# A change to a kernel

A Trainium2 kernel in raw Bass. Each change is traced through the code before it is run; then its result is given, and at the end why.

## The inputs

From the reference program:

~~~python
D_MODEL = 1024
BATCH = 1
SEQ = 256
DEPTH = 1
HG_HEADS = 8
HG_KEY_DIM = 128
HG_VAL_DIM = D_MODEL // HG_HEADS
HG_KEY = HG_HEADS * HG_KEY_DIM
HG_VAL = HG_HEADS * HG_VAL_DIM
HG_CHUNK = 64
SG_GROUPS = 8
SG_GROUP_DIM = 64
SG_WIDTH = SG_GROUPS * SG_GROUP_DIM
SG_CHUNK = 128
FFN_HIDDEN = ((8 * D_MODEL // 3 + 255) // 256) * 256
PLE_DIM = 256
EPS = 1e-6
IN_SPLITS = (HG_KEY, HG_KEY, HG_KEY, HG_VAL, HG_VAL, SG_WIDTH, SG_WIDTH, D_MODEL, D_MODEL)
N_IN = HG_KEY * 3 + HG_VAL * 2 + SG_WIDTH * 2 + D_MODEL * 2
DEPTH_2 = 2
N_MIXERS = 2
FOURIER_GROUPS = 4
FOURIER_GROUP_DIM = D_MODEL // FOURIER_GROUPS
RET_HEADS = 4
RET_QK_DIM = D_MODEL // RET_HEADS
RET_V_DIM = 2 * RET_QK_DIM
RET_CHUNK = 128
ROPE_BASE = 10000.0
D_FF = -(-8 * D_MODEL // (3 * 256)) * 256
_drawn_inputs = setup_inputs
def setup_inputs(seed=0):
    out = dict(first_inputs(seed))
    for name, value in second_inputs(seed + 1).items():
        if name != "x":
            out[name + "_2"] = value
    return out
def setup_inputs(seed=0):
    import zlib
    import numpy as np
    out = dict(_drawn_inputs(seed))
    spreads = {}
    factors = {'sg_b': 2.684,
     'sg_ln_b': 5.742,
     'b_ada_2': 6.359,
     'norm_mix_g_2': 8.0,
     'norm_ffn_g_2': 8.0,
     'final_norm_g_2': 2.824,
     'b_ada_final_2': 4.281}
    for name, (base, spread) in spreads.items():
        noise = np.random.default_rng([zlib.crc32(name.encode()), seed]).standard_normal(out[name].shape)
        drawn = base * np.exp(spread * noise) if base else spread * noise
        out[name] = __import__('jax').numpy.asarray(drawn.astype(out[name].dtype))
    for name, factor in factors.items():
        out[name] = (out[name] * factor).astype(out[name].dtype)
    return out
~~~

## The kernel

This version passes the check below. Parts that the changes do not touch are left out, as marked.

~~~python
from contextlib import ExitStack
import concourse.bass as bass
from concourse import mybir
F32 = mybir.dt.float32
F32R = mybir.dt.float32r
U8 = mybir.dt.uint8
ALU = mybir.AluOpType
ACT = mybir.ActivationFunctionType
AX = mybir.AxisListType
P = 128
S = 256
TT = S // P
D = 1024
KT = D // P
# ... lines 15 to 19 left out
RH = 4
RV = 512
# ... lines 22 to 34 stand in the diff
NW = 0
for _name, _n in STAGES:
    W0[_name] = NW
    NW += _n
FIRST = 2
ADA_FIRST = 1
BANKS = 4
# ... lines 42 to 48 stand in the diff
ADA_TICKS += [W0["rg"] + 5, W0["rg"] + 7] + [W0["ro"] + j for j in range(3)]
ADA_TICKS += ffn_adas("ffn2") + [W0["down2"] + j for j in (2, 4)]
assert len(ADA_TICKS) == NADA
ADA_AT = {w: a for a, w in enumerate(ADA_TICKS)}
# ... lines 53 to 63 left out
ORDER = stream_order()
# ... lines 65 to 67 left out
NCOL = 0
# ... lines 69 to 72 left out
def plan_psum():
    use, u = {}, 0
    for name, n in [("zu", 1), ("zv", 1), ("qa", 1), ("fa", 1), ("ba", 1), ("zi", 2), ("zg", 2),
                    ("qb", 1), ("fb", 1), ("bb", 1), ("ga", 2), ("gb", 2), ("wb", 2), ("wa", 2),
                    ("wout", 2), ("ffn0", GROUPS), ("down0", 2), ("pleg", 2),
# ... lines 78 to 80 left out
        u += n
    jobs, release, split, counts, splits, k = {}, [], {}, {}, 0, 0
# ... lines 83 to 89 stand in the diff
             ("norm3", 4, "norm"), ("h1", GROUPS, "split"), ("rows1", 2, "row_copied"),
             ("norm4", 4, "norm"), ("sc", 4, "sc_read"), ("rows2", 2, "row_copied"),
             ("av", 8, "av_read"), ("ty", 8, "split"), ("norm5", 4, "norm"),
             ("h2", GROUPS, "split"), ("rows3", 2, "row_copied"), ("rows4", 2, "row_copied"), ("rows5", 2, "row_copied")]
    for name, n, kind in table:
        jobs[name] = k
        for _ in range(n):
# ... lines 97 to 100 left out
            sem = {"norm": ("norm_read", "norm_act")[half], "split": "lo_done"}.get(kind, kind)
# ... lines 102 to 107 left out
    return use, jobs, release, split
USE, JOB, RELEASE, SPLIT = plan_psum()
# ... lines 110 to 118 stand in the diff
NRQ = 0
for _name, _n in [("norm0", 2), ("ln", 2), ("pva", 2), ("pvb", 2), ("mix", 4), ("ffn", 2),
                  ("norm2", 2), ("norm3", 2), ("norm4", 2), ("av", 8), ("norm5", 2), ("norm6", 2)]:
    RQ[_name] = NRQ
    NRQ += _n
SS = {q: n + 1 for n, q in enumerate(RQ[name] + t for name, k in [
    ("norm0", 2), ("mix", 4), ("ffn", 2), ("norm2", 2), ("norm3", 2), ("norm4", 2), ("norm5", 2), ("norm6", 2)]
    for t in range(k))}
def program(nc, stream, x, pT, cols, rows, sg_wT, masks, ident, dft, rot, decay, out):
    with ExitStack() as ctx:
        base = (nc.sbuf_base + 255) // 256 * 256
        def sb(name, kb, shape, dt=F32):
            return nc.alloc_sbuf_tensor_at(name, shape, dt, offset=int(base + kb * 1024))
        raw = sb("raw", 0, [P, RAW, 2048])
        w_hi = sb("w_hi", 24, [P, WS, 2048], F32R)
        w_lo = sb("w_lo", 56, [P, WS, 2048], F32R)
        ht = [sb("ht_hi", 96, [P, KT, S], F32R), sb("ht_lo", 104, [P, KT, S], F32R)]
# ... lines 136 to 139 left out
        ones_r = sb("ones", 172.5, [P, P], F32R)
        ones = ones_r[:].bitcast(F32)
        col = sb("col", 173, [P, NCOL])
# ... lines 143 to 154 left out
        zg = sb("zg", 185.25, [P, TT, D])
# ... lines 156 to 166 left out
        sq = sb("sq", 136, [P, HH, S])
        sk = sb("sk", 140, [P, HH, S])
        at = sb("at", 144, [P, 2, HH, S])
        u = sb("u", 152, [P, TT, 512])
        bt = [sb("bt_hi", 181.25, [P, TT, 512], F32R), sb("bt_lo", 152, [P, TT, 512], F32R)]
        mskf = sb("mskf", 88, [P, 8, P])
# ... lines 173 to 180 stand in the diff
        prod = sb("prod", 92, [P, 2, TT, 256])
        csr = sb("csr", 112, [P, 2, 768])
        cs = [sb("cs_hi", 185.25, [P, 2, 768], F32R), sb("cs_lo", 191.25, [P, 2, 768], F32R)]
        grow = [sb("grow0", 201.25, [P, D]), sb("grow1", 197.25, [P, D])]
        tt = [sb("tt_hi", 112, [P, TT, 4, 2 * HALF], F32R), sb("tt_lo", 134, [P, TT, 4, 2 * HALF], F32R)]
        qr = sb("qr", 112, [P, RH, 2, S])
# ... lines 187 to 189 left out
        ar_hi = sb("ar_hi", 144, [P, RH, 2, S], F32R)
        ar_lo = sb("ar_lo", 88, [P, RH, 2, S], F32R)
        yr = [sb("yr0", 120, [P, RH * RV]), sb("yr1", 88, [P, RH * RV])]
        gg = sb("gg", 185.25, [P, TT, RH * RV])
        dt = sb("dt", 88, [P, RH, 2, S])
# ... lines 195 to 201 stand in the diff
        tp = [ctx.enter_context(nc.psum_tensor(f"tp{i}", [P, 512], F32)) for i in range(BANKS)]
        warm = tp[BANKS - 1]
        sems = {}
        def sem(name):
            if name not in sems:
                sems[name] = ctx.enter_context(nc.semaphore(name))
# ... lines 208 to 214 stand in the diff
        half_ready = sem("half_ready")
        evac = [sem("evac0"), sem("evac1")]
        tp_done = sem("tp_done")
# ... lines 218 to 224 left out
        rstd_done = sem("rstd_done")
        xn_done = sem("xn_done")
        x_ready = sem("x_ready")
        x_in = [sem("x_in0"), sem("x_in1")]
        small_in = sem("small_in")
# ... lines 230 to 233 left out
        p_in = sem("p_in")
# ... lines 235 to 256 left out
        merged = sem("merged")
        silu_done = sem("silu_done")
        pt_hi = sem("pt_hi")
        pt_done = sem("pt_done")
# ... lines 261 to 271 left out
        ar_done = sem("ar_done")
        def colv(name, i, n=1):
# ... lines 274 to 297 stand in the diff
            for n, (t, a, b) in enumerate([(0, 0, D)] + [(1, a, b) for a, b in LAST]):
                sp.wait_ge(out_ready, n + 1)
                sp.dma_start(out[t, :, a:b], outb[:, t, a:b]).then_inc(out_done, 16)
            sp.wait_ge(out_done, 64)
        @block.gpsimd
        def _(pool):
            g = nc.gpsimd
            g.memset(ones[:], 1.0)
            g.memset(expo[:], -0.5).then_inc(consts, 1)
            pool.wait_ge(consts, 1)
            def rsqrt(q, n=1, w=1):
                for r in range(q, q + n):
# ... lines 310 to 320 stand in the diff
            rsqrt(RQ["ln"], 2)
            rsqrt(RQ["pva"], 2, 4)
            rsqrt(RQ["pvb"], 2, 4)
            pool.wait_ge(tp_done, JOB["ta"] + 4)
            pool.dma_start(prow[:].rearrange("p a b -> p (a b)"),
                           rows[2:4, :].rearrange("(o a) b -> o (a b)", o=1).to_broadcast([P, 2 * D])).then_inc(prow_in, 16)
# ... lines 327 to 334 stand in the diff
            pool.dma_start(csr[:], dft).then_inc(dft_in, 16)
            rsqrt(RQ["norm2"], 2)
            rsqrt(RQ["norm3"], 2)
            pool.wait_ge(tp_done, JOB["rows1"] + 2)
# ... lines 339 to 345 left out
        def _(pe):
            def passes(a, b):
                return [(a[1], b[0]), (a[0], b[0]), (a[0], b[1])]
            wsp = (w_hi, w_lo)
            def wait_chunk(w):
                pe.wait_ge(raw_done, pieces_done(AT_RAW["w", w]))
            def claim_pair(use):
                if use >= 2:
                    wait_evac(pe, use - 2)
            def claim(k):
                if k >= BANKS:
                    name, value = RELEASE[k - BANKS]
                    pe.wait_ge(sem(name), value)
            def wide_part(w, use, c, t):
# ... lines 360 to 364 left out
                if t == TT - 1:
                    mm.then_inc(w_used, 1)
# ... lines 367 to 375 left out
            def feat(w, use, c):
# ... lines 377 to 385 left out
                mm.then_inc(w_used, 1)
            def turned_head(w, use, norm, split):
                for c in range(4):
                    wait_chunk(w + c)
                    if c < 2:
                        wait_split(split, c + 1)
# ... lines 392 to 423 left out
            def outer_by_pieces(w, n, use, src, before, after):
                def part(c, t, a0, b0, dst, first=0):
# ... lines 426 to 463 left out
                for c in range(n - 4, n):
                    part(c, 1, 768, D, tp[BANKS - 1][:, 0:256], n - 4).then_inc(w_used, 1)
            def tiles(a):
                return lambda part, k, t: a[part][:, k, t * P:(t + 1) * P]
            def turn(k, srcs):
# ... lines 469 to 471 left out
                mm.then_inc(tp_done, 1)
# ... lines 473 to 481 left out
            def gate_rows(name, n_done, dg=dg):
                pe.wait_ge(dg_done, n_done)
                for half in range(2):
# ... lines 485 to 490 left out
                    mm.then_inc(tp_done, 1)
# ... lines 492 to 500 left out
            def down(name, jobs, after, last=False):
# ... lines 502 to 504 left out
                after = {(0, 1): lambda: hidden(name.replace("down", "ffn"), jobs, GROUPS - 1), **after}
                if not last:
# ... lines 507 to 527 stand in the diff
                    wide_chunk(W0[name] + lv, USE[name] + lv // 2, lv % 2)
                    pe.wait_ge(hg_staged, 8 * half + lv + 1)
                    if lv == 0:
                        pe.wait_ge(hg_sk0, half + 1)
                    for s in range(2):
# ... lines 533 to 537 left out
                        mm.then_inc(tp_done, 1)
            def across(half):
# ... lines 540 to 542 left out
                for s in range(2):
# ... lines 544 to 549 left out
                    mm.then_inc(tp_done, 1)
            def values(half):
                pe.wait_ge(sem("p_copied"), 16 * half + 16)
                pe.wait_ge(sem("off_copied"), 2 * half + 2)
                for t in range(TT):
# ... lines 555 to 561 left out
                    mm.then_inc(tp_done, 1)
            pe.wait_ge(consts, 1)
            for n in range(WARM):
                pe.matmul(warm[:, 384:512], ones[:], ones[:], start=(n == 0), stop=(n == WARM - 1))
            def first_tile(t, half, ready, n):
                pe.wait_ge(ready, n)
                turn(tile_job("norm0", t, half), [xn[:, t, (4 * half + k) * P:(4 * half + k + 1) * P] for k in range(4)])
# ... lines 569 to 605 stand in the diff
                    feat(W0[name] + c, USE[name], c)
                    if name == "ba" and c == 0:
                        pe.wait_ge(ln_done, 2)
                        pe.wait_ge(sgu_in, 48)
                        for t in range(TT):
# ... lines 611 to 615 left out
                            mm.then_inc(tp_done, 1)
            levels(0, "zi")
            for n, name in enumerate(("qb", "fb", "bb")):
# ... lines 619 to 626 left out
                if n == 0:
                    wait_evac(pe, USE["zi"] + 1)
# ... lines 629 to 631 left out
            outer(W0["wb"], 2, USE["wb"], lambda part, k, t: bt[part][:, t, k * P:(k + 1) * P],
                  after={(0, 0): lambda: across(1), (1, 0): lambda: values(1),
                         (0, 1): turn_tile("ta", zg, 0, a_out, 3)})
            outer(W0["wa"], 4, USE["wa"], tiles(gt),
                  before={(0, 0): lambda: wait_split("ta", 2), (0, 1): lambda: wait_split("ta", 4)},
                  after={(1, 0): turn_tile("ta", zg, 1, a_out, 4),
                         (0, 1): turn_tile("tm", ga, 0, merged, 1)})
            outer(W0["wout"], 4, USE["wout"], tiles(ht),
# ... lines 640 to 646 stand in the diff
                  before={(0, 0): lambda: wait_split("tx", 2), (0, 1): lambda: wait_split("tx", 4)},
                  after={(2, 0): turn_tile("tx", xres, 1, x_ready, 4),
                         (2, 1): turn_tile("norm2", xn, 0, xn_done, 5)})
            pe.wait_ge(cs_done, 1)
            def features(name, t, normed):
                for gr in range(4):
# ... lines 653 to 662 left out
                    mm.then_inc(tp_done, 1)
# ... lines 664 to 677 left out
            wait_evac(pe, USE["pleg"])
            wait_evac(pe, USE["pleg"] + 1)
            tokens("dft1", 0, (0, 1))
            turn_tile("norm2", xn, 1, xn_done, 6)()
# ... lines 682 to 685 left out
            outer(W0["fo"], 4, USE["fo"], tiles(ht),
                  before={(c, 0): lambda c=c: pe.wait_ge(mix_lo, max(c + 1, 2)) for c in range(4)},
                  after={(1, 1): turn_tile("norm3", xn, 0, xn_done, 7)})
# ... lines 689 to 731 left out
            outer(W0["ro"], 8, USE["ro"], tiles(gt),
                  before={(0, 0): lambda: wait_split("ty", 2), (2, 0): lambda: wait_split("ty", 4),
                          (4, 0): lambda: wait_split("ty", 6), (6, 0): lambda: wait_split("ty", 8)},
                  after={(0, 1): lambda: turn_head(RH - 1), (5, 1): turn_tile("norm5", xn, 0, xn_done, 11)})
# ... lines 736 to 739 left out
        def _(act):
            sc = nc.scalar
            def split_hi(w):
                if w >= NW:
                    return
                n = AT_RAW["w", w]
                wait_landed(act, n)
                if w >= WS:
                    at_least(act, w_used, w - WS + 1)
                sc.activation(w_hi[:, w % WS, :], raw[:, n % RAW, :], ACT.Copy).then_inc(hi_done, 1)
            def tick(w):
                split_hi(w + WS)
            def pair_ready(w):
                at_least(act, w_used, w + 1)
# ... lines 754 to 762 left out
            def norm_squares(q, t, n_x):
                act.wait_ge(x_ready, n_x) if n_x else act.wait_ge(x_in[t], 16)
                sc.activation(xn[:, t, :], xres[:, t, :], ACT.Square, accum_out=st[:, q, 0, 0:1]).then_inc(ss_done, 1)
# ... lines 766 to 796 left out
            def _four(a, k):
                act.wait_ge(tp_done, k + 1)
                return a.rearrange("p (k s) -> p k s", k=4)
            def stage_level(half, lv):
                if lv == 0:
                    if half:
                        act.wait_ge(tp_done, JOB["pa"] + 16)
                    act.wait_ge(evac[USE["qa" if half == 0 else "qb"] % 2], USE["qa" if half == 0 else "qb"] // 2 + 1)
                    sc.activation(sq[:], qf[:], ACT.Copy).then_inc(hg_staged, 1)
# ... lines 806 to 810 left out
                act.wait_ge(tp_done, JOB["pa" if half == 0 else "pb"] + 2 * lv)
# ... lines 812 to 814 left out
                sc.activation(v[5][:, :, 1, :], v[3][:, :, 1, :], ACT.Copy).then_inc(hg_staged, 1)
            def across(half):
                for s in range(2):
                    k = JOB["offa" if half == 0 else "offb"] + s
                    act.wait_ge(tp_done, k + 1)
                    if half:
                        act.wait_ge(tp_done, JOB["pva"] + 2)
                    sc.activation(at[:, s, :, (1 - s) * P:(2 - s) * P], tp[k % BANKS][:].rearrange("p (a b) -> p a b", a=HH),
                                  ACT.Copy).then_inc(sem("off_copied"), 1)
            def value_squares(half):
                for t in range(TT):
                    k = JOB["pva" if half == 0 else "pvb"] + t
                    act.wait_ge(tp_done, k + 1)
                    if half:
                        act.wait_ge(a_out, 2)
                    sc.activation(osq[:, t, :], tp[k % BANKS][:], ACT.Square).then_inc(pv_sq, 1)
# ... lines 831 to 833 left out
            def ffn(name, jobs):
                w, use = W0[name], USE[name]
                for j in range(GROUPS):
                    pair_ready(w + 2 * j + 1)
                    if j >= 2:
                        act.wait_ge(tp_done, JOB[jobs] + j - 1)
                    sc.activation(prod[:, j % 2, :, :], pair[(use + j) % 2][:, :, 0:256], ACT.Silu).then_inc(silu_done, 1)
# ... lines 841 to 844 left out
            def _two(a, k):
                act.wait_ge(tp_done, k + 1)
                return a.rearrange("p (a b) -> p a b", a=2)
            def gate_rows(name, row):
                for half in range(2):
                    k = JOB[name] + half
# ... lines 851 to 887 stand in the diff
                if half:
                    act.wait_ge(tp_done, JOB["offa"] + 2)
                    across(0)
                pair_ready(W0[q] + 1)
                as4 = "p a (b s) -> p (a b) s"
                sc.activation(qf[:], pair[USE[q] % 2][:].rearrange(as4, b=2), ACT.Silu).then_inc(evac[USE[q] % 2], 1)
                if half == 0:
                    act.wait_ge(crow_in, 16)
                    sc.activation(crow[:], crow[:], ACT.Silu).then_inc(ca_done, 1)
# ... lines 897 to 903 left out
                sc.activation(kf[:], pair[USE[f] % 2][:].rearrange(as4, b=2), ACT.Sigmoid, scale=-1.0).then_inc(evac[USE[f] % 2], 1)
# ... lines 905 to 911 left out
                sc.activation(kb[:], pair[USE[b] % 2][:].rearrange(as4, b=2), ACT.Sigmoid, scale=-1.0).then_inc(evac[USE[b] % 2], 1)
# ... lines 913 to 948 left out
            turned_tile("tm", ht, 0)
            tick(W0["wa"] + 1)
            tick(W0["wa"] + 2)
# ... lines 952 to 979 stand in the diff
            for c in range(GROUPS - 4):
# ... lines 981 to 983 left out
            post_squares(RQ["ffn"], 0, w + GROUPS - 1, USE["down0"], 4)
# ... lines 985 to 993 left out
            sc.activation(cs[0][:], csr[:], ACT.Copy).then_inc(cs_hi, 1)
            w = W0["pleg"] + 3
            def dft_his(name, t, groups):
                for gr in groups:
                    k = JOB[name] + gr
                    act.wait_ge(tp_done, k + 1)
                    hi(k, tt[0][:, t, gr, :], tp[k % BANKS][:, 0:2 * HALF])
            for t in range(TT):
# ... lines 1002 to 1005 left out
                sc.activation(gsig[:, t, :].rearrange("p (a b) -> p a b", a=2), pair[(USE["pleg"] + t) % 2][:],
                              ACT.Sigmoid).then_inc(evac[(USE["pleg"] + t) % 2], 1)
# ... lines 1008 to 1018 left out
            def mix_his(groups):
                for gr in groups:
                    act.wait_ge(mix_done, gr + 1)
                    sc.activation(ht[0][:, 2 * gr:2 * gr + 2, :], mixed(gr).rearrange("p (a b) -> p a b", a=2),
                                  ACT.Copy).then_inc(mix_hi, 1)
# ... lines 1024 to 1089 left out
        def _(dve):
# ... lines 1091 to 1096 left out
            def as_f32(a):
                return a.bitcast(F32)
            whi32 = as_f32(w_hi[:])
            ht32, gt32, tt32 = as_f32(ht[0][:]), as_f32(gt[0][:]), as_f32(tt[0][:])
            def split_lo(w):
                if w >= NW:
                    return
                n = AT_RAW["w", w]
                dve.wait_ge(hi_done, pieces_done(w))
                v.tensor_tensor(w_lo[:, w % WS, :], raw[:, n % RAW, :], whi32[:, w % WS, :],
                                ALU.subtract).then_inc(raw_done, 1)
# ... lines 1108 to 1115 left out
            def tick(w):
                split_lo(w + WS)
                if w in ADA_STATIC:
                    ada(ADA_STATIC[w])
# ... lines 1120 to 1124 left out
            def mean(q):
                dve.wait_ge(ss_done, SS[q])
                v.tensor_scalar(st[:, q, 1, 0:1], st[:, q, 0, 0:1], 1.0 / D, EPS, ALU.mult, ALU.add).then_inc(ms_done, 1)
            def mean_square(q):
                mean(q)
                dve.wait_ge(rstd_done, q + 1)
            def two(a):
                return a.rearrange("p (a b) -> p a b", a=2)
            def norm(q, t, before=None):
# ... lines 1134 to 1148 left out
            def norm_lo(name, t, half):
                k = tile_job(name, t, half)
                dve.wait_ge(t_hi, SPLIT[k] + 1)
                where = (slice(None), slice(4 * half, 4 * half + 4), slice(t * P, (t + 1) * P))
                v.tensor_tensor(ht[1][where], hb[:, k % 2, :].rearrange("p (k s) -> p k s", k=4), ht32[where],
                                ALU.subtract).then_inc(lo_done, 1)
# ... lines 1155 to 1248 left out
            def query_updates(half, lv):
                h = 1 << (lv - 1)
                nb = HH * S // (2 * h)
                qa, qc, fa, fc = [a[:].rearrange("p a (b two h) -> p (a b) two h", two=2, h=h) for a in (qf, qb, tf, tb)]
# ... lines 1253 to 1259 left out
            def key_updates(half, lv):
                h = 1 << (lv - 1)
                nb = HH * S // (2 * h)
                ka, kc, fa, fc = [a[:].rearrange("p a (b two h) -> p (a b) two h", two=2, h=h) for a in (kf, kb, tf, tb)]
# ... lines 1264 to 1267 left out
            def totals(half, lv):
                h = 1 << (lv - 1)
                fa, fc = [a[:].rearrange("p a (b two h) -> p (a b) two h", two=2, h=h) for a in (tf, tb)]
# ... lines 1271 to 1274 left out
            def take_scores(half, lv):
                for s in range(2):
                    k = JOB["pa" if half == 0 else "pb"] + 2 * lv + s
                    dve.wait_ge(tp_done, k + 1)
# ... lines 1279 to 1281 left out
                    v.copy_predicated(at[:, s, :, s * P:(s + 1) * P], msk[:, lv:lv + 1, :].to_broadcast([P, HH, P]),
                                      tp[k % BANKS][:].rearrange("p (a b) -> p a b", a=HH)).then_inc(sem("p_copied"), 1)
# ... lines 1284 to 1288 left out
            def head_outputs(half, t):
                q = RQ["pva" if half == 0 else "pvb"] + t
                k = JOB["pva" if half == 0 else "pvb"] + t
                dve.wait_ge(rstd_done, q + 1)
# ... lines 1293 to 1300 left out
            def lo_piece(w, q):
                part = slice(q * 512, (q + 1) * 512)
                dve.wait_ge(hi_done, PIECES * w + q + 1)
                v.tensor_tensor(w_lo[:, w, part], raw[:, w, part], whi32[:, w, part], ALU.subtract).then_inc(raw_done, 1)
            def first_norm(t, half, done):
                part = slice(half * 512, (half + 1) * 512)
                v.tensor_scalar(xn[:, t, part], xres[:, t, part], st[:, RQ["norm0"] + t, 2, 0:1], None,
                                ALU.mult).then_inc(done, 1)
            def first_scaled(half):
# ... lines 1310 to 1336 stand in the diff
            dve.wait_ge(lb_e, 2)
            link(v.reciprocal(lbt[:, 2, :], lbt[:, 1, :]))
# ... lines 1339 to 1345 stand in the diff
            for t in range(TT):
                link(v.bn_stats(bn[:, t, :], vg[:, t, :]))
                link(v.bn_aggr(mv[:, t, :], bn[:, t, :]))
                q = RQ["ln"] + t
                v.tensor_scalar(st[:, q, 1, 0:1], mv[:, t, 1:2], EPS, None, ALU.add).then_inc(ms_done, 1)
                dve.wait_ge(rstd_done, q + 1)
# ... lines 1352 to 1359 stand in the diff
                    dve.wait_ge(tp_done, k + 1)
                    v.tensor_tensor(vg[:, t, :].rearrange("p (a b) -> p a b", a=8), tp[k % BANKS][:].rearrange("p (a b) -> p a b", a=8),
# ... lines 1362 to 1384 left out
            for half in range(2):
                wait_evac(dve, USE["zg"] + half)
# ... lines 1387 to 1404 left out
            def merge(t):
                ready(USE["wa"], t, W0["wa"] + 3, 2)
                p = (USE["wa"] + t) % 2
                v.tensor_tensor(two(ga[:, t, :]), two(ga[:, t, :]), pair[p][:], ALU.mult).then_inc(evac[p], 1)
                wait_evac(dve, USE["wa"] + t)
                v.tensor_tensor(ga[:, t, :], ga[:, t, :], gb[:, t, :], ALU.add).then_inc(merged, 1)
# ... lines 1411 to 1421 left out
            turned_tile("tm", ht, ht32, 0)
# ... lines 1423 to 1427 left out
            turned_tile("tm", ht, ht32, 1)
            ada(ADA_AT[LATE_ADA])
            dve.wait_ge(prow_in, 16)
            w = W0["wout"]
            def scale_norm(q, t):
                dve.wait_ge(rstd_done, q + 1)
                v.tensor_scalar(xn[:, t, :], xres[:, t, :], st[:, q, 2, 0:1], None, ALU.mult).then_inc(xn_done, 1)
# ... lines 1435 to 1454 stand in the diff
            for c in range(GROUPS - 4):
                tick(w + c)
# ... lines 1457 to 1470 left out
            v.tensor_tensor(cs[1][:], csr[:], as_f32(cs[0][:]), ALU.subtract).then_inc(cs_done, 1)
            w = W0["pleg"] + 3
            def dft_los(name, t, groups):
                for gr in groups:
                    k = JOB[name] + gr
# ... lines 1476 to 1482 stand in the diff
                v.tensor_tensor(xres[:, t, :], xres[:, t, :], xn[:, t, :], ALU.add).then_inc(x_ready, 1)
                if t:
                    dft_los("dft1", 0, (1,))
                norm(RQ["norm2"] + t, t)
# ... lines 1487 to 1493 left out
            def mix_los(groups):
                for gr in groups:
                    dve.wait_ge(mix_hi, gr + 1)
                    v.tensor_tensor(ht[1][:, 2 * gr:2 * gr + 2, :], mixed(gr).rearrange("p (a b) -> p a b", a=2),
                                    ht32[:, 2 * gr:2 * gr + 2, :], ALU.subtract).then_inc(mix_lo, 1)
# ... lines 1499 to 1529 left out
            def value_los(name, gr):
                use = USE[name] + gr % 2
                dve.wait_ge(v_hi, gr + 1)
                v.tensor_tensor(vr_lo[gr][:], pair[use % 2][:], vr32[:, :, gr * RV:(gr + 1) * RV],
                                ALU.subtract).then_inc(evac[use % 2], 1)
# ... lines 1535 to 1672 left out
def kernel(**inputs):
# ... lines 1674 to 1678 left out
    def deep(w, n):
        k, cols = w.shape
# ... lines 1681 to 1711 left out
    for half, h in enumerate("ab"):
# ... lines 1713 to 1717 left out
    stream = np.stack([(weights if kind == "w" else adas)[n] for kind, n in ORDER])
# ... lines 1719 to 1744 left out
    arrays = {
        "stream": stream,
        "x": get("x")[0].reshape(TT, P, D).transpose(1, 0, 2),
        "pT": get("p")[0, 0].T.reshape(2, P, S).transpose(1, 0, 2),
        "cols": table, "rows": rows,
# ... lines 1750 to 1756 stand in the diff
        args.append(nc.dram_tensor(name, a.shape, mybir.dt.from_np(a.dtype), kind="ExternalInput").ap())
    args.append(nc.dram_tensor("out", (TT, P, D), F32, kind="ExternalOutput").ap())
    program(nc, *args)
    r = run_bass_kernel_spmd(nc, [arrays], core_ids=[0])
    return np.ascontiguousarray(r.results[0]["out"]).reshape(1, S, D)
~~~

## The check

Each version is built for the chip and then run in the instruction-level simulator with its race detector on. The run must end, and the outputs must be finite and agree with the reference within bounds. A version can fail by a data race, a semaphore race, a deadlock, NaN or inf, wrong values, a read of memory that it has not written, or a refusal by the build. The simulator fills memory that was never written with NaN and refuses most reads of bytes that still belong to an earlier tile. The race detector takes semaphore waits and drains, with what follows from them, as order. Queue order serves between TensorE's matmuls and transposes, except in the row-tile case below; on another engine it does not order a compute instruction's write after an earlier compute instruction's read, whatever the distance. It also counts as data races, when nothing orders them, two engines on one PSUM bank and 32-partition quadrant, reads included; two matmuls from different row tiles of one tiling mode into one bank and quadrant; and two Pool instructions in which different Q7 cores both read or both write the same 16 partitions, the cores being counted from each operand's start partition. A wait on an engine's compute instruction covers its earlier compute instructions. Most reads of SBUF or PSUM bytes last written under another tensor's name are refused, padding included.

## Change 1, to the kernel above

~~~diff
--- before.py
+++ after.py
@@ -22,13 +22,13 @@
 EPS = 1e-6
 LAST = ((0, 512), (512, 768), (768, 1024))
 TINY = 1.1754943508222875e-38
-WARM = 18
+WARM = 12
 RAW = 3
 WS = 4
 GROUPS = FT // 2
-STAGES = [("zu", 2), ("zv", 2), ("qa", 2), ("fa", 2), ("ba", 2), ("zi", 4), ("zg", 4),
+STAGES = [("ple", 1), ("zu", 2), ("zv", 2), ("qa", 2), ("fa", 2), ("ba", 2), ("zi", 4), ("zg", 4),
           ("qb", 2), ("fb", 2), ("bb", 2), ("ga", 4), ("gb", 4), ("wb", 2), ("wa", 4),
-          ("wout", 4), ("ple", 1), ("ffn0", 2 * GROUPS), ("down0", GROUPS), ("pleg", 4),
+          ("wout", 4), ("ffn0", 2 * GROUPS), ("down0", GROUPS), ("pleg", 4),
           ("fo", 4), ("ffn1", 2 * GROUPS), ("down1", GROUPS), ("rva", 4), ("rq", 4), ("rk", 4), ("rvb", 4),
           ("rg", 8), ("ro", 8), ("ffn2", 2 * GROUPS), ("down2", GROUPS)]
 W0 = {}
@@ -42,7 +42,7 @@
 NADA = 56
 def ffn_adas(name):
     return [W0[name] + 2 * j - 1 for j in range(ADA_FIRST, GROUPS)]
-ADA_TICKS = [6, 8, 18, 20, 31, 33, 37]
+ADA_TICKS = [7, 9, 19, 21, 32, 34, 38]
 ADA_TICKS += ffn_adas("ffn0") + [W0["down0"] + j for j in (1, 3, 5)]
 ADA_TICKS += ffn_adas("ffn1") + [W0["down1"] + j for j in (1, 3)]
 ADA_TICKS += [W0["rva"] + 1, W0["rva"] + 3, W0["rq"] + 1, W0["rq"] + 3, W0["rk"], W0["rvb"], W0["rvb"] + 2]
@@ -83,7 +83,7 @@
     table = [("norm0", 4, "norm"), ("sgu", 2, "sgu_read"), ("pa", 16, "p_copied"),
              ("offa", 2, "off_copied"), ("pva", 2, "pv_read"), ("tb", 2, "split"), ("pb", 16, "p_copied"),
              ("offb", 2, "off_copied"), ("pvb", 2, "pv_read"), ("ta", 4, "split"),
-             ("tm", 4, "split"), ("norm1", 2, "norm"), ("ple", 4, "ple_read"), ("norm1b", 2, "norm"),
+             ("tm", 4, "split"), ("norm1", 4, "norm"),
              ("h0", GROUPS, "split"), ("tx", 4, "split"),
              ("norm2", 2, "norm"), ("dft1", 4, "split"),
              ("norm2b", 2, "norm"), ("rows0", 2, "row_copied"), ("dft1b", 4, "split"),
@@ -110,9 +110,9 @@
 def tile_job(name, t, half=0):
     if name == "norm0":
         return JOB[name] + 2 * half + t
-    return (JOB[name + "b"] if name in ("norm1", "norm2") and t else JOB[name] + 2 * t) + half
+    return (JOB[name + "b"] if name == "norm2" and t else JOB[name] + 2 * t) + half
 PIECES = 4
-FINE = 2
+FINE = 3
 def pieces_done(n):
     return n + 1 + (PIECES - 1) * min(n + 1, FINE)
 RQ = {}
@@ -173,8 +173,8 @@
         osq = sb("osq", 88, [P, TT, 512])
         on = sb("on", 92, [P, TT, 512])
         prow = sb("prow", 185.25, [P, 2, D])
-        praw = sb("praw", 193.25, [P, 2, S])
-        pt = [sb("pt_hi", 195.25, [P, 2, S], F32R), sb("pt_lo", 197.25, [P, 2, S], F32R)]
+        praw = sb("praw", 112, [P, 2, S])
+        pt = [sb("pt_hi", 114, [P, 2, S], F32R), sb("pt_lo", 116, [P, 2, S], F32R)]
         dg = [sb("dg_hi", 88, [P, KT, P], F32R), sb("dg_lo", 92, [P, KT, P], F32R)]
         dgb = [sb("dgb_hi", 185.25, [P, KT, P], F32R), sb("dgb_lo", 189.25, [P, KT, P], F32R)]
         modr = sb("modr", 174.3125, [P, 2, KT], F32R)
@@ -195,7 +195,7 @@
         rt = sb("rt", 205.25, [P, 2, S])
         rab = sb("rab", 164, [P, 2, 4, S])
         gsig = sb("gsig", 118, [P, TT, D])
-        plex = sb("plex", 199.25, [P, TT, D])
+        plex = sb("plex", 207.25, [P, TT, D])
         outb = sb("outb", 185.25, [P, TT, D])
         gfin = sb("gfin", 193.25, [P, D])
         pair = [ctx.enter_context(nc.psum_tensor(f"pair{i}", [P, 2, 512], F32)) for i in range(2)]
@@ -208,7 +208,10 @@
             return sems[name]
         landed = [sem(f"landed{i}") for i in range(RAW)]
         first_in = [sem(f"first_in{q}") for q in range(PIECES)]
+        next_in = [sem(f"next_in{q}") for q in range(PIECES)]
         xn_half = sem("xn_half")
+        ple_done = sem("ple_done")
+        ple_read = sem("ple_read")
         raw_done = sem("raw_done")
         hi_done = sem("hi_done")
         w_used = sem("w_used")
@@ -274,24 +277,35 @@
             return col[:, COLS[name] + i:COLS[name] + i + n]
         def mixed(gr):
             return pair[(USE["fo"] + gr // 2) % 2][:, gr % 2, :]
+        def embedding(t, half):
+            if t == 0:
+                return pair[1][:, half, :]
+            return tp[BANKS - 1][:] if half else pair[0][:, 1, :]
         def at_least(eng, s, value):
             if value > 0:
                 eng.wait_ge(s, value)
         def wait_evac(eng, use):
             eng.wait_ge(evac[use % 2], use // 2 + 1)
         def wait_landed(eng, n):
-            eng.wait_ge(landed[n % RAW], 16 * (n // RAW + (n % RAW > 0)))
+            eng.wait_ge(landed[n % RAW], 16 * (n // RAW + (n % RAW > 1)))
         block = ctx.enter_context(nc.Block())
         @block.sync
         def _(sp):
+            def piece(n, q, sem):
+                part = slice(q * 512, (q + 1) * 512)
+                sp.dma_start(raw[:, n, part], stream[n][:, part]).then_inc(sem[q], 16)
+            sp.dma_start(praw[:], pT).then_inc(p_in, 16)
+            piece(0, 0, first_in)
             sp.dma_start(xres[:, 0, :], x[:, 0, :]).then_inc(x_in[0], 16)
+            piece(0, 1, first_in)
+            piece(0, 2, first_in)
             sp.dma_start(idn[:], ident).then_inc(small_in, 16)
+            sp.dma_start(col[:], cols).then_inc(small_in, 16)
+            piece(0, 3, first_in)
             sp.dma_start(xres[:, 1, :], x[:, 1, :]).then_inc(x_in[1], 16)
-            sp.dma_start(col[:], cols).then_inc(small_in, 16)
             for q in range(PIECES):
-                sp.dma_start(raw[:, 0, q * 512:(q + 1) * 512], stream[0][:, q * 512:(q + 1) * 512]).then_inc(first_in[q], 16)
-            for n in range(1, RAW):
-                sp.dma_start(raw[:, n, :], stream[n]).then_inc(landed[n], 16)
+                piece(1, q, next_in)
+            sp.dma_start(raw[:, 2, :], stream[2]).then_inc(landed[2], 16)
             for n in range(RAW, NRAW):
                 sp.wait_ge(raw_done, pieces_done(n - RAW))
                 sp.dma_start(raw[:, n % RAW, :], stream[n]).then_inc(landed[n % RAW], 16)
@@ -310,11 +324,11 @@
                     pool.wait_ge(ms_done, r + 1)
                     g.tensor_tensor(st[:, r, 2, 0:w], st[:, r, 1, 0:w], expo[:, 0:w], ALU.pow).then_inc(rstd_done, 1)
             rsqrt(RQ["norm0"], 2)
-            pool.wait_ge(hi_done, pieces_done(2))
+            pool.wait_ge(hi_done, pieces_done(3))
             pool.dma_start(sgw[:], sg_wT).then_inc(sgu_in, 16)
             pool.dma_start(lnrow[:, 0, :], rows[0:1, 0:512].to_broadcast([P, 512])).then_inc(sgu_in, 16)
             pool.dma_start(lnrow[:, 1, :], rows[0:1, 512:1024].to_broadcast([P, 512])).then_inc(sgu_in, 16)
-            pool.wait_ge(hi_done, pieces_done(5))
+            pool.wait_ge(hi_done, pieces_done(6))
             pool.dma_start(crow[:], rows[4:5, :].to_broadcast([P, D])).then_inc(crow_in, 16)
             pool.dma_start(hgrow[:].rearrange("p a b -> p (a b)"), rows[1:2, :].to_broadcast([P, D])).then_inc(hg_in, 16)
             pool.dma_start(mskf[:], masks).then_inc(hg_in, 16)
@@ -327,8 +341,6 @@
             for t in range(TT):
                 pool.wait_ge(tp_done, JOB["tm"] + 2 * t + 2)
                 pool.dma_start(xres[:, t, :], x[:, t, :]).then_inc(x_again[t], 16)
-            pool.wait_ge(merged, 2)
-            pool.dma_start(praw[:], pT).then_inc(p_in, 16)
             rsqrt(RQ["mix"], 4)
             rsqrt(RQ["ffn"], 2)
             pool.wait_ge(w_used, W0["down0"] + GROUPS)
@@ -507,21 +519,23 @@
                     outer(W0[name], GROUPS, USE[name], tiles(gt), before=before, after=after)
                 else:
                     outer_by_pieces(W0[name], GROUPS, USE[name], tiles(gt), before, after)
-            def embed():
-                pe.wait_ge(pt_done, 1)
-                w = W0["ple"]
-                wait_chunk(w)
-                for n in range(4):
-                    t, half = n // 2, n % 2
-                    claim(JOB["ple"] + n)
-                    for k in range(2):
-                        for m, (a, b) in enumerate([(1, 0), (0, 0), (0, 1)]):
-                            mm = pe.matmul(tp[(JOB["ple"] + n) % BANKS][:], pt[a][:, k, t * P:(t + 1) * P],
-                                           wsp[b][:, w % WS, k * D + half * 512:k * D + half * 512 + 512],
-                                           start=(k == 0 and m == 0), stop=(k == 1 and m == 2))
-                    mm.then_inc(tp_done, 1)
-                claim_pair(USE["ffn0"])
-                pe.matmul(pair[USE["ffn0"] % 2][:, 0, 0:16], ones[:], ones[:, 0:16], start=True, stop=True).then_inc(w_used, 1)
+            def embed(q):
+                k, half = q // 2, q % 2
+                part = slice(q * 512, (q + 1) * 512)
+                for t in range(TT):
+                    out = embedding(t, half)
+                    tk = slice(t * P, (t + 1) * P)
+                    if t == 0:
+                        pe.wait_ge(hi_done, q + 1)
+                    pe.matmul(out, pt[0][:, k, tk], w_hi[:, 0, part], start=(k == 0), stop=False)
+                    if t == 0:
+                        pe.wait_ge(pt_done, 1)
+                    pe.matmul(out, pt[1][:, k, tk], w_hi[:, 0, part], start=False, stop=False)
+                    if t == 0:
+                        pe.wait_ge(raw_done, q + 1)
+                    mm = pe.matmul(out, pt[0][:, k, tk], w_lo[:, 0, part], start=False, stop=(k == 1))
+                if k == 1:
+                    mm.then_inc(ple_done, 1)
             def levels(half, name):
                 job = JOB["pa" if half == 0 else "pb"]
                 for lv in range(8):
@@ -569,37 +583,42 @@
             def first_part(c, t, after={}):
                 n = SPLIT[tile_job("norm0", t, c)] + 1
                 for k in range(4):
-                    piece = PIECES * c + k + 1
+                    piece = PIECES * (c + 1) + k + 1
                     if t == 0:
                         pe.wait_ge(hi_done, piece)
                     if k == 0:
                         pe.wait_ge(t_hi, n)
                     out = pair[USE["zu"] % 2][:, t, :]
                     ki, tk, wk = 4 * c + k, slice(t * P, (t + 1) * P), slice(k * 512, (k + 1) * 512)
-                    pe.matmul(out, ht[0][:, ki, tk], w_hi[:, c, wk], start=(c == 0 and k == 0), stop=False)
+                    pe.matmul(out, ht[0][:, ki, tk], w_hi[:, c + 1, wk], start=(c == 0 and k == 0), stop=False)
                     if t == 0:
                         pe.wait_ge(raw_done, piece)
-                    pe.matmul(out, ht[0][:, ki, tk], w_lo[:, c, wk], start=False, stop=False)
+                    pe.matmul(out, ht[0][:, ki, tk], w_lo[:, c + 1, wk], start=False, stop=False)
                     if k == 0:
                         pe.wait_ge(lo_done, n)
-                    mm = pe.matmul(out, ht[1][:, ki, tk], w_hi[:, c, wk], start=False, stop=(c == 1 and k == 3))
+                    mm = pe.matmul(out, ht[1][:, ki, tk], w_hi[:, c + 1, wk], start=False, stop=(c == 1 and k == 3))
                     if k in after:
                         after[k]()
                 if t == TT - 1:
                     mm.then_inc(w_used, 1)
-            def keep_warm(n):
-                for _ in range(n):
-                    pe.matmul(warm[:, 384:512], ones[:], ones[:], start=True, stop=True)
-            def next_halves():
-                first_tile(1, 0, xn_half, 2)
-                first_tile(0, 1, xn_done, 1)
+            def last_tile():
+                pe.wait_ge(ple_read, 2)
+                first_tile(1, 1, xn_done, 2)
+            pe.wait_ge(pt_hi, 1)
+            embed(0)
+            embed(1)
             pe.wait_ge(small_in, 32)
             first_tile(0, 0, xn_half, 1)
-            keep_warm(8)
-            first_part(0, 0, after={0: next_halves})
-            first_part(0, 1, after={1: lambda: first_tile(1, 1, xn_done, 2)})
+            embed(2)
+            embed(3)
+            pe.matmul(tp[1][:, 0:16], ones[:], ones[:, 0:16], start=True, stop=True).then_inc(w_used, 1)
+            first_tile(0, 1, xn_done, 1)
+            first_part(0, 0, after={1: lambda: first_tile(1, 0, xn_half, 2)})
+            pe.wait_ge(ple_read, 1)
+            first_part(0, 1, after={3: last_tile})
             first_part(1, 0)
             first_part(1, 1)
+            pe.wait_ge(ple_read, 4)
             wide(W0["zv"], USE["zv"])
             for name in ("qa", "fa", "ba"):
                 for c in range(2):
@@ -640,7 +659,6 @@
                   before={(0, 0): lambda: wait_split("tm", 2), (0, 1): lambda: wait_split("tm", 4)},
                   after={(1, 0): turn_tile("tm", ga, 1, merged, 2),
                          (2, 1): turn_tile("norm1", xn, 0, xn_done, 3)})
-            embed()
             ffn("ffn0", "h0", turn_tile("norm1", xn, 1, xn_done, 4), "norm1")
             down("down0", "h0", after={(GROUPS - 2, 1): turn_tile("tx", xres, 0, x_ready, 3)})
             outer(W0["pleg"], 4, USE["pleg"], tiles(ht),
@@ -851,37 +869,51 @@
                     act.wait_ge(tp_done, k + 1)
                     sc.activation(row[:, half * 512:(half + 1) * 512], tp[k % BANKS][:], ACT.Copy).then_inc(sem("row_copied"), 1)
             def hi_piece(w, q):
-                act.wait_ge(first_in[q], 16) if w == 0 else wait_landed(act, w)
+                if w < 2:
+                    act.wait_ge((first_in, next_in)[w][q], 16)
+                else:
+                    wait_landed(act, w)
                 sc.activation(w_hi[:, w, q * 512:(q + 1) * 512], raw[:, w, q * 512:(q + 1) * 512],
                               ACT.Copy).then_inc(hi_done, 1)
             def first_scaled(half):
                 norm_scaled("norm0", 1, colv("mix_pre", 0, 8), None, hb[:, tile_job("norm0", 1, half) % 2, :], half)
+            def embedded(t, half):
+                act.wait_ge(ple_done, half + 1)
+                sc.activation(plex[:, t, half * 512:(half + 1) * 512], embedding(t, half), ACT.Copy).then_inc(ple_read, 1)
+            act.wait_ge(p_in, 16)
+            sc.activation(pt[0][:], praw[:], ACT.Copy).then_inc(pt_hi, 1)
+            hi_piece(0, 0)
             norm_squares(RQ["norm0"], 0, 0)
-            norm_squares(RQ["norm0"] + 1, 1, 0)
-            for q in range(2):
+            for q in range(1, PIECES):
                 hi_piece(0, q)
             norm_hi("norm0", 0, 0)
-            for q in range(2, PIECES):
-                hi_piece(0, q)
+            norm_squares(RQ["norm0"] + 1, 1, 0)
+            hi_piece(1, 0)
+            embedded(1, 0)
+            for q in range(1, PIECES):
+                hi_piece(1, q)
             first_scaled(0)
             norm_hi("norm0", 1, 0)
+            embedded(1, 1)
             for q in range(PIECES):
-                hi_piece(1, q)
+                hi_piece(2, q)
             norm_hi("norm0", 0, 1)
             first_scaled(1)
             norm_hi("norm0", 1, 1)
-            for w in range(2, WS):
-                split_hi(w)
+            embedded(0, 0)
+            embedded(0, 1)
+            split_hi(3)
+            tick(0)
             act.wait_ge(lb_e, 1)
             sc.activation(lbt[:, 1, :], lbt[:, 0, :], ACT.Exp).then_inc(lb_e, 1)
-            tick(0)
-            pair_ready(1)
+            tick(1)
+            pair_ready(2)
             evacuate(u[:], USE["zu"], ACT.Gelu)
-            tick(1)
             tick(2)
-            pair_ready(3)
+            tick(3)
+            pair_ready(4)
             evacuate(vg[:], USE["zv"], ACT.Gelu)
-            tick(3)
+            tick(4)
             def head_gates(half):
                 q, f, b = ("qa", "fa", "ba") if half == 0 else ("qb", "fb", "bb")
                 tick(W0[q])
@@ -952,28 +984,17 @@
             tick(W0["wa"] + 3)
             turned_tile("tm", ht, 1)
             w = W0["wout"]
-            def embedded(n):
-                k = JOB["ple"] + n
-                act.wait_ge(tp_done, k + 1)
-                sc.activation(plex[:, n // 2, n % 2 * 512:(n % 2 + 1) * 512], tp[k % BANKS][:],
-                              ACT.Copy).then_inc(sem("ple_read"), 1)
             post_squares(RQ["mix"], 0, w + 3, USE["wout"], 3)
             tick(w)
             norm_squares(RQ["mix"] + 1, 0, 1)
-            act.wait_ge(p_in, 16)
-            sc.activation(pt[0][:], praw[:], ACT.Copy).then_inc(pt_hi, 1)
             tick(w + 1)
             for half in range(2):
                 norm_scaled("norm1", 0, colv("ffn_pre", 0, 8), None, hb[:, tile_job("norm1", 0, half) % 2, :], half)
                 norm_hi("norm1", 0, half)
+            tick(w + 2)
             post_squares(RQ["mix"] + 2, 1, w + 3, USE["wout"], 3)
-            embedded(0)
-            tick(w + 2)
             tick(w + 3)
             norm_squares(RQ["mix"] + 3, 1, 2)
-            for n in range(1, 4):
-                embedded(n)
-            tick(W0["ple"])
             norm_his("norm1", 1, colv("ffn_pre", 0, 8))
             ffn("ffn0", "h0")
             w = W0["down0"]
@@ -1310,27 +1331,33 @@
                 k = tile_job("norm0", 0, half)
                 scaled("norm0", 0, colv("mix_pre", 0, 8), None, hb[:, k % 2, :], half)
                 dve.wait_ge(norm_read, RELEASE[k][1])
-            mean_square(RQ["norm0"])
+            dve.wait_ge(pt_hi, 1)
+            v.tensor_tensor(pt[1][:], praw[:], as_f32(pt[0][:]), ALU.subtract).then_inc(pt_done, 1)
+            lo_piece(0, 0)
+            mean(RQ["norm0"])
+            lo_piece(0, 1)
+            dve.wait_ge(rstd_done, RQ["norm0"] + 1)
             first_norm(0, 0, xn_half)
             first_norm(0, 1, xn_done)
+            lo_piece(0, 2)
             dve.wait_ge(small_in, 32)
+            first_scaled(0)
+            lo_piece(0, 3)
+            norm_lo("norm0", 0, 0)
             mean(RQ["norm0"] + 1)
-            first_scaled(0)
+            lo_piece(1, 0)
             dve.wait_ge(rstd_done, RQ["norm0"] + 2)
             first_norm(1, 0, xn_half)
-            lo_piece(0, 0)
-            norm_lo("norm0", 0, 0)
             for q in range(1, PIECES):
-                lo_piece(0, q)
+                lo_piece(1, q)
             first_norm(1, 1, xn_done)
             norm_lo("norm0", 1, 0)
             first_scaled(1)
-            lo_piece(1, 0)
+            lo_piece(2, 0)
             norm_lo("norm0", 0, 1)
             for q in range(1, PIECES):
-                lo_piece(1, q)
+                lo_piece(2, q)
             norm_lo("norm0", 1, 1)
-            split_lo(2)
             split_lo(3)
             gamma = colv("gamma", 0, 16)
             v.tensor_tensor(lbt[:, 0, :], gamma, gamma, ALU.subtract).then_inc(lb_e, 1)
@@ -1339,7 +1366,7 @@
             link(v.tensor_tensor(lbt[:, 3, :], lbt[:, 1, :], lbt[:, 2, :], ALU.mult))
             link(v.tensor_tensor(lbt[:, 4, :], lbt[:, 3, :], lbt[:, 3, :], ALU.subtract))
             link(v.tensor_scalar(lbt[:, 0, :], lbt[:, 4, :], -1.0, 1.0, ALU.mult, ALU.add))
-            for w in range(3):
+            for w in range(4):
                 tick(w)
             wait_evac(dve, USE["zv"])
             dve.wait_ge(sgu_in, 48)
@@ -1352,8 +1379,8 @@
                 link(v.tensor_scalar(vg[:, t, :], vg[:, t, :], mv[:, t, 0:1], st[:, q, 2, 0:1], ALU.subtract, ALU.mult))
                 link(v.tensor_tensor(vg[:, t, :], vg[:, t, :], lnrow[:, 0, :], ALU.mult))
                 v.tensor_tensor(vg[:, t, :], vg[:, t, :], lnrow[:, 1, :], ALU.add).then_inc(ln_done, 1)
-                tick(3 + t)
-            tick(5)
+                tick(4 + t)
+            tick(6)
             def gate_positions():
                 for t in range(TT):
                     k = JOB["sgu"] + t
@@ -1435,20 +1462,17 @@
             dve.wait_ge(x_again[0], 16)
             post(RQ["mix"], 0, USE["wout"], prow[:, 0, :])
             mean(RQ["mix"] + 1)
-            dve.wait_ge(pt_hi, 1)
-            v.tensor_tensor(pt[1][:], praw[:], as_f32(pt[0][:]), ALU.subtract).then_inc(pt_done, 1)
             scale_norm(RQ["mix"] + 1, 0)
             tick(w)
             tick(w + 1)
             norm_lo("norm1", 0, 0)
             norm_lo("norm1", 0, 1)
+            tick(w + 2)
             dve.wait_ge(x_again[1], 16)
             post(RQ["mix"] + 2, 1, USE["wout"], prow[:, 0, :])
-            tick(w + 2)
+            tick(w + 3)
             mean(RQ["mix"] + 3)
-            tick(w + 3)
             scale_norm(RQ["mix"] + 3, 1)
-            tick(W0["ple"])
             norm_jobs("norm1", 1, colv("ffn_pre", 0, 8))
             ffn("ffn0", "h0")
             w = W0["down0"]
@@ -1476,7 +1500,7 @@
                     lo(k, tt[1][:, t, gr, :], tt32[:, t, gr, :], tp[k % BANKS][:, 0:2 * HALF])
             for t in range(TT):
                 wait_evac(dve, USE["pleg"] + t)
-                dve.wait_ge(sem("ple_read"), 2 * t + 2)
+                dve.wait_ge(ple_read, 4)
                 link(v.tensor_tensor(xn[:, t, :], plex[:, t, :], gsig[:, t, :], ALU.mult))
                 if t:
                     dft_los("dft1", 0, (0,))
@@ -1750,7 +1774,7 @@
         "sg_wT": get("sg_w")[0].transpose(2, 0, 1),
         "masks": masks, "ident": np.eye(P, dtype=f32), "dft": dft, "rot": rot, "decay": decay,
     }
-    nc = bacc.Bacc("TRN2", target_bir_lowering=False, num_devices=1)
+    nc = bacc.Bacc("TRN2", target_bir_lowering=False, num_devices=1, dynamic_dma_scratch_size=8192)
     args = []
     for name, a in arrays.items():
         arrays[name] = a = np.ascontiguousarray(a)
~~~

### Trace

**Step 1. The diff, hunk by hunk.**
- WARM goes from 18 to 12. Stage "ple" becomes chunk 0, and every stage before "ffn0" moves up one. ADA_TICKS literals go up by one.
- The job table loses "ple" (4) and merges "norm1b" into "norm1" (4). `tile_job` follows. FINE becomes 3.
- praw and pt move to 112..118 KiB, plex to 207.25 KiB. New semaphores are next_in and ple_done.
- `embedding` maps t=0 to both banks of pair[1], and t=1 to pair[0][:,1] and tp[3]. `wait_landed` uses `> 1`. SP sends pT and chunk pieces first.
- Pool thresholds shift, and its pT load goes away.
- PE gets `embed(q)`, a new `first_part`, `last_tile`, and a new order of transposes and embedding matmuls. The late `embed()` goes.
- ACT and DVE heads are rebuilt, and their late ple work goes. The wait before plex is used becomes 4. DMA scratch becomes 8192.

**Step 2. Counts.** With FINE=3, `pieces_done` gives 4, 8, 12, 13 for n=0..3. ACT issues four pieces each of chunks 0, 1 and 2, then `split_hi(3)`, for 13 hi_done increments. DVE matches with raw_done. Chunks 0 and 1 arrive on first_in and next_in, so landed[0] and landed[1] begin at n=3 and 4 (threshold 16). landed[2] has 16 at n=2 and 32 at n=5. The formula agrees. W0["ffn0"] is 43 both before and after, so later stages stay put. `stream_order` and LATE_ADA are not printed.

**Step 3. Space.** plex ends at 215.25 KiB above base. The former top is rt, ending at 207.25 KiB, under 208 KiB usable. That is 224 less 16 of DMA scratch, as the Trainium skill's SBUF page states. With 8 KiB of scratch the usable amount is 216 KiB = 221184 bytes, and 215.25 KiB = 220416 bytes. The sum leaves 768 bytes for base rounding, the same margin as before. grow0 ends at 205.25 and rt at 207.25, so plex is clear of both.

**Step 4. Embedding arithmetic.** q=0..3 gives k=0,0,1,1 and half=0,1,0,1. The old column offset k*D + half*512 equals q*512. Each of the four outputs starts at k=0 and ends at k=1 in its own bank. ple_done reaches 1 after `embed(2)` and 2 after `embed(3)`. The six products per output match the old ones. `pt[1]` is guarded by pt_done, `w_lo[:, 0, part]` by raw_done q+1.

**Step 5. Bank reuse by embedding.** `first_part(0, 0)` writes pair[0][:,0], which is free. `first_part(0, 1)` writes pair[0][:,1] after `pe.wait_ge(ple_read, 1)`, and ACT's first evacuation is `embedded(1, 0)`, which is that bank. tp[3] is rewritten in `last_tile` after ple_read 2, which is `embedded(1, 1)`. pair[1] is rewritten by "zv" after ple_read 4. These close. Warm matmuls in tp[3] precede the embedding on the same engine.

**Step 6. Job counter for norm0.** JOB["norm0"] is 0, and `return JOB[name] + 2 * half + t` gives (t,half): (0,0)=0, (1,0)=1, (0,1)=2, (1,1)=3, in banks tp[0]..tp[3]. Each job ends in `mm.then_inc(tp_done, 1)`, one shared counter. Readers take `wait_ge(tp_done, k + 1)`, as `_four` shows. That is sound only if PE issues jobs in index order.

**Step 7. Is the order kept?** The old code ran `first_tile(0, 0, ...)`, then `next_halves` with `first_tile(1, 0, xn_half, 2)` and `first_tile(0, 1, xn_done, 1)`, then `first_tile(1, 1, ...)`. That is 0, 1, 2, 3. The new code runs `first_tile(0, 0, xn_half, 1)`, then `first_tile(0, 1, xn_done, 1)`, and only inside `first_part(0, 0, after={1: ...})` does it run `first_tile(1, 0, xn_half, 2)`. That is 0, 2, 1, 3. tp_done becomes 2 when job 2 has filled tp[2], while tp[1] holds only the 16 columns of the tiny matmul that increments w_used.

**Step 8. Who waits for job 1?** ACT's `first_scaled(0)` is `norm_scaled("norm0", 1, ..., hb[:, tile_job("norm0", 1, half) % 2, :], half)` and reads tp[1]. Its body is left out; the job scheme gives it threshold 1+1=2. That value is met by job 2. Could another wait order it? Before it ACT waits on next_in pieces, ple_done 1 (after `embed(2)`), norm_read 1 and the loads of p, x and chunk 0. None follows job 1's transposes. PE's side waits only for xn_half 2 and piece 6 before writing tp[1], neither of which depends on ACT's read of tp[1]. The pair is unordered.

**Step 9. Which symptom?** In time, ACT still has `hi_piece(1, 2)` and `hi_piece(1, 3)` to run when PE may reach job 1, so the data may happen to be there. If ACT is first, it reads unwritten columns. Either way the detector sees PE writes and an ACT read in one bank and quadrant without order. The Trainium skill's PSUM page makes a simultaneous TensorE write and ScalarE read of one bank × quadrant a collision. The increments all come from PE in sequence, so the wait itself is not ambiguous between engines.

**Step 10. Other jobs.** Job 0 waits for 1 and is right. Job 2 on DVE waits for 3, met after job 1, which covers the earlier job 2. Job 3 waits for 4. Only job 1 is exposed. No cycle shows: job 1 needs xn_half 2, which DVE issues before any work on tp[1]'s result. DVE's `norm_lo("norm0", 1, 0)` follows after.

**Step 11. Late stage.** Removing four ple jobs keeps banks and hb parity modulo 4. norm1's t=1 jobs become 2 and 3, and claims fall on tm's lo_done. `claim_pair(USE["ffn0"])` left with embed; the head of the ffn is not printed. ACT ticks 0..4 meet the heads at W0["qa"]=5, and DVE ticks 0..6 meet them at W0["fa"]=7, without gap. Some other users of 112..118 KiB are in unprinted lines.

**Step 12. Weighing.** The swapped jobs 1 and 2 leave ACT's read of tp[1] guarded by a count that job 2 supplies. The missing order holds on every schedule, whereas an unwritten read depends on timing. The forecast is a reported data race on tp[1] between the PE transposes of job 1 and ACT's `first_scaled(0)`. What remains uncertain is the unprinted wait inside `norm_scaled`.

Verdict before the run: it fails with a data race (chance of passing: 6 in 100).

### Result

The version read memory that it had not written, or went out of bounds.

~~~text
RuntimeError: Attempt to read data for psum tensor tp1 (id: 4) accessed memory that's partially uninitialized
~~~

## Trying a fix

Steps 7 and 8 found it; the run shows step 9's other symptom. Job 2 supplies the second tp_done, so `first_scaled(0)` reads `tp1` holding only the tiny matmul's 16 columns, hence partially uninitialized. The repair restores job order on PE, which the ACT and DVE sequences already follow.

~~~diff
--- before.py
+++ after.py
@@ -613,6 +613,6 @@
             embed(3)
             pe.matmul(tp[1][:, 0:16], ones[:], ones[:, 0:16], start=True, stop=True).then_inc(w_used, 1)
-            first_tile(0, 1, xn_done, 1)
-            first_part(0, 0, after={1: lambda: first_tile(1, 0, xn_half, 2)})
+            first_part(0, 0, after={1: lambda: first_tile(1, 0, xn_half, 2),
+                                    2: lambda: first_tile(0, 1, xn_done, 1)})
             pe.wait_ge(ple_read, 1)
             first_part(0, 1, after={3: last_tile})
~~~

PE now issues jobs 0, 1, 2, 3, so each `tp_done` threshold names its own job. No cycle appears: DVE raises `xn_half` to 2 before it waits for job 1, and `xn_done` reaches 1 earlier still. DVE needs job 2 only in `first_scaled(1)`. Banks and increments are unchanged. The remaining risk is a fault this one hid, likely in the left-out release counts for the merged `norm1` or in other users of 112 to 118 KiB. Chance of passing: 77 in 100.

The patched version passed the check.

The run confirms that issuing 0, 1, 2, 3 cures the fault; the patched version was not run on a chip. It adds no wait. It gives up job 2's place ahead of `first_part(0, 0)`, while the embedding stays in front. That `first_scaled(0)` waits for 2 still rests on the left-out `norm_scaled`. The forecast's risks about release counts and 112 to 118 KiB, a guess at left-out lines, did not show.

## Why change 1 failed

The deciding rule comes from the code: every job adds 1 to one count, so a wait for k + 1 covers job k only if PE issues it among its first k + 1 jobs. Before the change `next_halves` gave that order, job 1 ahead of job 2, so a count of 2 meant that job 1's bank was filled.

A run on a chip could go wrong: the early wait lets ACT read stale columns, and by the Trainium skill's PSUM page a TensorE write and a ScalarE read at once in one bank × quadrant collide.

The trace in hindsight. Steps 6 to 8 found the real cause. Step 9 chose the wrong symptom: "Either way the detector sees PE writes and an ACT read in one bank and quadrant without order". It named the case in which ACT reads first but did not follow it to its end, where the simulator refuses the read at once.

It also leaned on `hi_piece(1, 2)` and `hi_piece(1, 3)` as a delay without tracing the other side. Job 1 needs DVE's `first_norm(1, 0, xn_half)`. It also stands behind the k = 1 matmuls of `first_part`, which need `raw_done` 6 from `lo_piece(1, 1)`, issued after that norm. Job 2 needs `xn_done` 1 and stands behind `embed(3)`, which needs `raw_done` 4 from `lo_piece(0, 3)`; DVE issues both earlier. So a gap between the two counts was visible.

Step 8's "PE's side waits only for xn_half 2 and piece 6" omits that `first_part(0, 0)` also waits on `t_hi` and `lo_done` before job 1. Step 12 ranked the read below the race although step 7 had noted the 16 columns. The patched version passed, so no second fault stood behind this one in the check.

To carry over. When a change reorders producers that share one completion count, check for each reader that its job is still issued no later than the increment that meets its count, or that another wait orders the two. A job issued earlier than its index, as job 2 here, stays covered. If a bank has had no full write yet, an early wait can surface as an uninitialized read rather than as a race.
